# A change to a kernel

A Trainium2 kernel in raw Bass for eight cores. Each change is traced through the code before it is run; then its result is given, and at the end why.

## The inputs

From the reference program:

~~~python
D_MODEL = 1024
BATCH = 4
SEQ = 8192
DEPTH = 1
HEAD_DIM = 64
ATTN_HEADS = 8
KV_HEADS = 2
Q_PER_KV = ATTN_HEADS // KV_HEADS
WINDOW = 128
BLOCK = 128
ATTN_WIDTH = ATTN_HEADS * HEAD_DIM
KV_WIDTH = KV_HEADS * HEAD_DIM
POOL_WINDOWS = (2, 4, 8, 16)
POOL_GROUPS = len(POOL_WINDOWS)
POOL_WIDTH = D_MODEL - ATTN_WIDTH
POOL_GROUP_DIM = POOL_WIDTH // POOL_GROUPS
MIX_WIDTH = ATTN_WIDTH + POOL_WIDTH
IN_WIDTH = ATTN_WIDTH + 2 * KV_WIDTH + POOL_WIDTH
D_FF = ((8 * D_MODEL // 3 + 127) // 128) * 128
N_MOD = 9
ALPHA = (2.0 * DEPTH) ** 0.25
BETA = (8.0 * DEPTH) ** -0.25
LN_EPS = 1e-5
NEG_INF = -1e30
kernel_name = "hybrid_swa_sink_pool_macaron_deepnorm_adaln"
def setup_inputs(seed: int = 0) -> dict:
    key = jax.random.key(seed)
    ks = jax.random.split(key, 24)
    L, D, F = DEPTH, D_MODEL, D_FF
    nrm = lambda k, shape, s: jax.random.normal(k, shape, jnp.float32) * s
    col_scale = jnp.concatenate([
        jnp.ones((ATTN_WIDTH + KV_WIDTH,), jnp.float32),
        jnp.full((KV_WIDTH + POOL_WIDTH,), BETA, jnp.float32)])
    return {
        "x": nrm(ks[0], (BATCH, SEQ, D), 1.0),
        "c": nrm(ks[1], (BATCH, D), 1.0),
        "w_ada": nrm(ks[2], (L, D, N_MOD * D), 0.5 * D ** -0.5),
        "b_ada": nrm(ks[3], (L, N_MOD * D), 0.02),
        "ffn1_w_gate": nrm(ks[4], (L, D, F), D ** -0.5),
        "ffn1_w_up": nrm(ks[5], (L, D, F), BETA * D ** -0.5),
        "ffn1_w_down": nrm(ks[6], (L, F, D), BETA * F ** -0.5),
        "ln1_g": 1.0 + nrm(ks[7], (L, D), 0.02),
        "ln1_b": nrm(ks[8], (L, D), 0.02),
        "w_in": nrm(ks[9], (L, D, IN_WIDTH), D ** -0.5) * col_scale,
        "attn_sinks": nrm(ks[10], (L, ATTN_HEADS), 0.5),
        "pool_w_mix": nrm(ks[11], (L, POOL_GROUPS, POOL_GROUP_DIM, POOL_GROUP_DIM), POOL_GROUP_DIM ** -0.5),
        "pool_scale": 1.0 + nrm(ks[12], (L, POOL_WIDTH), 0.1),
        "w_out": nrm(ks[13], (L, MIX_WIDTH, D), BETA * MIX_WIDTH ** -0.5),
        "ln2_g": 1.0 + nrm(ks[14], (L, D), 0.02),
        "ln2_b": nrm(ks[15], (L, D), 0.02),
        "ffn2_w_gate": nrm(ks[16], (L, D, F), D ** -0.5),
        "ffn2_w_up": nrm(ks[17], (L, D, F), BETA * D ** -0.5),
        "ffn2_w_down": nrm(ks[18], (L, F, D), BETA * F ** -0.5),
        "ln3_g": 1.0 + nrm(ks[19], (L, D), 0.02),
        "ln3_b": nrm(ks[20], (L, D), 0.02),
    }
~~~

## The kernel

This version passes the check below. Parts that the changes do not touch are left out, as marked.

~~~python
import numpy as np
import ml_dtypes
from contextlib import ExitStack
import concourse.bass as bass
import concourse.mybir as mybir
from concourse.bass_utils import run_bass_kernel_spmd
F32 = mybir.dt.float32
BF16 = mybir.dt.bfloat16
U16 = mybir.dt.uint16
ALU = mybir.AluOpType
AF = mybir.ActivationFunctionType
AX = mybir.AxisListType
D = 1024
FF = 2816
NFC = 22
NGRP = 11
# ... lines 17 to 20 left out
ALPHA = 2.0 ** 0.25
LN_EPS = 1e-5
# ... lines 23 to 27 left out
    def __init__(self, name, lo=None, hi=None):
        self.name = name
        self.lo, self.hi = lo, hi
# ... lines 31 to 34 left out
class Op:
    __slots__ = ("eng", "fn", "reads", "writes", "dur", "dma", "nbytes", "waits", "lag", "soft")
    def __init__(self, eng, fn, reads=(), writes=(), dur=0.1, dma=None, nbytes=0, waits=(), lag=0.0):
        self.lag = lag
        self.soft = 0.0
        self.eng, self.fn, self.dur, self.dma, self.nbytes, self.waits = eng, fn, dur, dma, nbytes, waits
        self.reads, self.writes = reads, writes
class Prog:
# ... lines 43 to 53 left out
        self.bufs = []
    def new_sem(self, name):
        self.sems[name] = self.es.enter_context(self.nc.semaphore(name))
        self.dcnt[name] = 0
        return name
    def buf(self, name, lo=None, hi=None):
        b = Buf(name, lo, hi)
        if lo is not None:
            b.over = [o for o in self.bufs if o.lo < hi and lo < o.hi]
            for o in b.over:
                o.over = list(o.over) + [b]
            self.bufs.append(b)
        return b
    def needs(self, op):
        need = {}
        def add(ev):
            if ev is not None and need.get(ev[0], 0) < ev[1]:
                need[ev[0]] = ev[1]
# ... lines 72 to 98 left out
    def emit(self, op):
        t = self.start(op)
        eng = op.eng
# ... lines 102 to 104 left out
        for k, v in self.needs(op).items():
            if k == eng and eng == "pe":
                continue
            if self.waited[eng].get(k, 0) >= v:
                continue
            self.waited[eng][k] = v
            wl.append((k, v))
        if op.dma is not None:
            self.dcnt[op.dma] += 16
            ev = (op.dma, self.dcnt[op.dma])
            if eng == "pool":
                if len(self.sw) >= 16:
                    t = max(t, self.sw[-16])
                self.free_at[eng] = t + 0.9
            else:
# ... lines 120 to 126 stand in the diff
        else:
            self.cnt[eng] += 1
            ev = (eng, self.cnt[eng])
            self.free_at[eng] = t + op.dur
# ... lines 131 to 139 left out
    def flush(self, block):
        qs, sems = self.q, self.sems
        def mk(eng):
            def body(e):
                for wl, fn, ev in qs[eng]:
                    for k, v in wl:
                        e.wait_ge(sems[k], v)
                    ins = fn(e)
                    ins.then_inc(sems[ev[0]], 1 if ev[0] in ENG else 16)
# ... lines 149 to 154 left out
class Ring:
    gives = 0
    def __init__(self, items):
        self.free = list(items)
    def take(self):
        return self.free.pop(0) if self.free else None
    def give(self, x):
        self.free.append(x)
        Ring.gives += 1
class Sched:
    def __init__(self, P):
        self.P = P
        self.live = []
        self.flags = set()
        self.last = None
    def spawn(self, gen, prio):
        self.live.append([gen, None, prio])
        Ring.gives += 1
    def run(self):
        P = self.P
# ... lines 175 to 205 left out
            except StopIteration:
                self.live.remove(s)
def build_program():
    nc = bass.Bass("TRN2", target_bir_lowering=False)
# ... lines 210 to 220 stand in the diff
    w_in = din("w_in_l", [8, 128, 1280])
    sinks_d = din("sinks_b", [128, 8])
    wmix_d = din("pool_w_mix", [4, 128, 128])
    pscale_d = din("pool_scale_p", [128, 4])
# ... lines 225 to 234 left out
    scr_wmo = nc.dram_tensor("scr_wmo", [128, 4, D], BF16).ap()
    scr_x1 = nc.dram_tensor("scr_x1", [TOK_IN, D], F32).ap()
    with ExitStack() as es:
        P = Prog(nc, es)
        S = Sched(P)
        flags = S.flags
        arena = es.enter_context(nc.sbuf_tensor("t_arena", [128, 207872 // 2], BF16))
        def view(lo, shape, dt=BF16):
# ... lines 243 to 245 left out
            nb = n * (4 if dt == F32 else 2)
# ... lines 247 to 254 left out
        class Tile:
            def __init__(self, name, lo, shape, dt=BF16):
                n = 1
                for s in shape:
                    n *= s
                self.ap = view(lo, shape, dt)
                self.buf = P.buf(name, lo, lo + n * (4 if dt == F32 else 2))
                self.name = name
                self.sem_name = None
                self.ring = None
            def sem(self):
                if self.sem_name is None:
                    self.sem_name = P.new_sem("d_" + self.name)
                return self.sem_name
        def sb(name, shape, dt=F32):
            return es.enter_context(nc.sbuf_tensor("t_" + name, list(shape), dt))
        G, W, A0, A1 = 0, 90112, 135168, 152064
        H0, H1, X0, N0, L0 = 168960, 175104, 181248, 193536, 199680
        ident = sb("ident_bf", [128, 128], BF16)
        masks = sb("masks", [128, 3, 128], BF16)
        negf = sb("negf", [128, 128])
        negsink = sb("negsink", [128, 8])
        sinkt = sb("sinkt", [128, 8])
# ... lines 278 to 295 stand in the diff
                self.f = ps[i]
                self.h = ps[i][:].bitcast(BF16)
                self.buf = P.buf(f"ps{i}")
                self.buf.one = True
        banks = [Bank(i) for i in range(8)]
        FB = Ring(banks[0:4])
        XB = Ring(banks[4:8])
        def take(ring):
            while True:
                x = ring.take()
                if x is not None:
                    return x
                yield None
        def until(*keys):
            while not all(k in flags for k in keys):
                yield None
# ... lines 312 to 314 left out
        XR = Ring(xs1)
        NR = Ring([Tile(f"n2b{i}", N0 + i * 2048, [1024]) for i in range(3)])
        def dmaq(eng, out, in_, tile_sem, reads=(), writes=(), nbytes=0, waits=()):
            return Op(eng, lambda e: e.dma_start(out=out, in_=in_), reads, writes, 0.1, tile_sem, nbytes, waits)
        def mm_n(n):
            return max(n / 2400.0, 0.065)
# ... lines 321 to 328 left out
        hTs = [HT("hT0", H0), HT("hT1", H1)]
        aTs = [AT("aT0", A0), AT("aT1", A1)]
        def ln_stats(src, B_src, eps):
            st, B_st = yield from take(st_ring)
# ... lines 333 to 337 left out
            yield Op("pool", lambda e: e.tensor_tensor(out=st[:, 14:15], in0=st[:, 14:15], in1=mhalf[:, 0:1], op=ALU.pow),
                     [B_st, B_mh], [B_st], 1.0)
            yield Op("dve", lambda e: e.tensor_scalar(out=st[:, 15:16], in0=st[:, 12:13], scalar1=st[:, 14:15], scalar2=-1.0,
                                                      op0=ALU.mult, op1=ALU.mult), [B_st], [B_st], 0.21)
            return st, B_st
# ... lines 343 to 349 stand in the diff
            else:
                x = keep
            st, B_st = yield from ln_stats(x.ap, x.buf, LN_EPS)
            while not n2:
# ... lines 354 to 360 stand in the diff
            kc = kcs
            out, src = hT.ap[:, kc, 0:T], bk.h[:, j * 384:j * 384 + T]
            sc, bi = msc[:, 2 * mi + 1, kc:kc + 1], msc[:, 2 * mi, kc:kc + 1]
            rd = [bk.buf, B_msc[2 * mi], B_msc[2 * mi + 1]]
# ... lines 365 to 373 left out
        def transposes(n2s, hT, mi, tag, prio):
            T = len(n2s) * 128
            for r in range(4):
                bk = yield from take(XB)
                def tr(e, r=r, bk=bk):
                    for j in range(2):
                        for b, n2 in enumerate(n2s):
                            ins = e.transpose(out=bk.h[:, j * 384 + b * 128:j * 384 + (b + 1) * 128],
# ... lines 382 to 391 left out
        def load_block(dram, gb, rd=()):
            def mk(x):
                return dmaq("sp", x.ap, dram[gb * 128:(gb + 1) * 128, :], x.sem(), rd, [x.buf], 524288)
            return mk
        def take_n2(k, box):
# ... lines 397 to 400 left out
                b.append(n2)
            Ring.gives += 1
            return n2s
        def pre_ffn1(t, hT, gate=()):
# ... lines 405 to 415 stand in the diff
            yield Op("act", lambda e: e.activation(out=sg[:, 0:T], in_=bg.f[:, 0:T], func=AF.Silu), [bg.buf], [B_sg], 0.19 + T / 1200)
            FB.give(bg)
            yield Op("dve", lambda e: e.tensor_tensor(out=aT.ap[:, fc, 0:T], in0=bu.f[:, 0:T], in1=sg[:, 0:T], op=ALU.mult),
                     [bu.buf, B_sg], [aT.bufs[fc]], (T + 130) / 960)
            FB.give(bu)
            sg_ring.give((sg, B_sg))
            flags.add(key)
        def ffn_mm(bk, w, gu, s2, hT, T):
            def mm(e):
                for kc in range(8):
# ... lines 426 to 442 stand in the diff
            st, B_st = yield from ln_stats(x.ap, x.buf, eps)
            yield act_affine(x.ap, x.ap, st, [x.buf, B_st], [x.buf])
            st_ring.give((st, B_st))
            yield Op("dve", lambda e: e.tensor_tensor(out=x.ap, in0=x.ap, in1=lnt[0].ap, op=ALU.mult), [x.buf, lnt[0].buf], [x.buf], 1.23)
# ... lines 447 to 461 left out
        def load_ln(lnt, i, gate=()):
            yield from until(*gate)
            for k, src in enumerate((lng_d[i], lnb_d[i])):
                yield dmaq("sp", lnt[k].ap, src.partition_broadcast(128), lnt[k].sem(), (), [lnt[k].buf], 524288)
        def add_evac(bk, x, h, key, ring=None):
# ... lines 467 to 470 left out
        def res_load(load, box, ring=None):
# ... lines 472 to 477 left out
        def down_first(aT):
            boxes = [[] for _ in range(3)]
            bks = []
# ... lines 481 to 483 left out
            for fc in range(NFC):
# ... lines 485 to 487 left out
                def mm(e, fc=fc):
                    for b in range(3):
                        for h in range(2):
                            ins = e.matmul(bks[2 * b + h][0].f[:], lhsT=aT.ap[:, fc, b * 128:(b + 1) * 128],
                                           rhs=wd1[fc].ap[:, h * 512:(h + 1) * 512], start=(fc == 0), stop=(fc == NFC - 1))
                    return ins
                yield Op("pe", mm, [aT.bufs[fc], wd1[fc].buf], [b[0].buf for b in bks], 6 * mm_n(512))
            for b in range(3):
# ... lines 496 to 499 left out
                def store(x, gb=b):
                    return dmaq("sp", scr_x1[gb * 128:(gb + 1) * 128, :], x.ap, x.sem(), [x.buf], [B_x1[gb]], 524288)
                S.spawn(after(ln_tail(boxes[b][0], ln1, EPS_POST, ("x1", b), store), ("ev1", 0, b, 0), ("ev1", 0, b, 1)), 1)
            flags.add(("S0", "down", 0))
        def down1(t, aT, tag):
            for b in range(3):
                gb = 3 * t + b
                box = []
                S.spawn(res_load(load_block(x_c, gb), box, XH if tag == "S9" and b == 1 else XR), 2)
                for h in range(2):
                    bk = yield from take(FB)
                    for part in range(2):
                        def mm(e, part=part, h=h, bk=bk, b=b):
                            for fc in range(part * 11, part * 11 + 11):
                                ins = e.matmul(bk.f[:], lhsT=aT.ap[:, fc, b * 128:(b + 1) * 128], rhs=wd1[fc].ap[:, h * 512:(h + 1) * 512],
                                               start=(fc == 0), stop=(fc == NFC - 1))
                            return ins
# ... lines 517 to 521 left out
                def store(x, gb=gb):
                    return dmaq("sp", scr_x1[gb * 128:(gb + 1) * 128, :], x.ap, x.sem(), [x.buf], [B_x1[gb]], 524288)
                S.spawn(after(ln_tail(box[0], ln1, EPS_POST, ("x1", gb), store), ("ev1", t, b, 0), ("ev1", t, b, 1)), 1)
# ... lines 525 to 633 stand in the diff
                if WST[k] < 0:
                    xs = x
                elif WST[k] in WST[:k]:
# ... lines 637 to 639 left out
            XR.give(xs)
            flags.add("wd1_all")
        def fold_one1(k, x):
# ... lines 643 to 659 stand in the diff
            yield dmaq("pool", wmixb.ap, wmix_d.rearrange("g c d -> c g d"), wmixb.sem(), (), [wmixb.buf], 262144)
            bk = yield from take(XB)
            def tr(e):
                for g in range(4):
                    ins = e.transpose(out=bk.h[:, g * 128:(g + 1) * 128], in_=wmixb.ap[:, g, :], identity=ident[:])
                return ins
            yield Op("pe", tr, [wmixb.buf, B_const], [bk.buf], 0.3)
            yield Op("act", lambda e: e.activation(out=wmixT.ap.rearrange("p g n -> p (g n)"), in_=bk.h[:, 0:512], func=AF.Copy),
                     [bk.buf], [wmixT.buf], 0.6)
            XB.give(bk)
# ... lines 670 to 712 stand in the diff
            flags.add(f"wd2_{ln}")
        d2_evs = {}
        lanes = [(P.buf(f"lane{i}"), P.new_sem(f"d_lane{i}")) for i in range(2)]
        def casts():
            yield from until(("S0", "down", 1))
            jobs = []
            for i in range(5):
                c = slice(i * 256, (i + 1) * 256)
                jobs.append((scr_win[:, :, c].rearrange("p k n -> k p n"), w_in[:, :, c], 1 << 20, None))
            for j in range(NGRP):
                jobs.append((scr_gu[j].rearrange("p k g n -> k p (g n)"), wgu_d[1][j], 1 << 21, j))
            t0 = max(P.free_at.values())
            for i, (dst, src, nb, j) in enumerate(jobs):
                op = dmaq("pool", dst, src, lanes[i % 2][1], (), [], nb)
                op.soft = t0
                t0 += nb / 90e3
                yield op
                cast_evs.setdefault(j, []).append(S.last)
            flags.add("casts")
        cast_evs = {}
        def p1_main():
# ... lines 734 to 739 left out
            for t in range(2, 9):
                yield from until(("t1", t, "hT"))
                yield from gateup1([(hTs[0], aTs[0])], ("T", t))
                if t < 8:
                    S.spawn(pre_ffn1(t + 1, hTs[0]), 2)
                else:
                    S.spawn(pre_ffn1(9, hTs[0]), 2)
# ... lines 747 to 762 stand in the diff
                    bu = yield from take(FB)
                    yield ffn_mm(bu, w, 1, fc % 2, hT, 384)
# ... lines 765 to 775 stand in the diff
        S.spawn(bg_work(), 3)
        S.spawn(casts(), 3)
        win = Tile("win", G, [8, 1280])
# ... lines 779 to 803 left out
        def p2_setup():
            yield from until(("S9", "slot", 2), "bg", "casts")
            evw = cast_evs[None]
            yield dmaq("sp", win.ap, scr_win, win.sem(), (), [win.buf], 2621440, tuple(evw))
# ... lines 808 to 812 left out
            yield dmaq("sp", woa.ap, scr_woa, woa.sem(), [B_woa], [woa.buf], 1048576)
            yield dmaq("sp", wmo.ap, scr_wmo, wmo.sem(), [B_wmo], [wmo.buf], 1048576)
            yield dmaq("sp", amat.ap, amat_d, amat.sem(), (), [amat.buf], 524288)
# ... lines 816 to 823 left out
        def stream2():
            yield from until(("S9", "gu"), "casts", "bg")
            for t in range(NT2):
                for j in range(NGRP):
                    w = yield from take(WR)
                    yield dmaq("sp", w.ap, scr_gu[j].rearrange("p a b c -> p (a b c)"), w.sem(), (), [w.buf], 1048576,
# ... lines 830 to 832 left out
                for h in range(2):
                    for s in range(3):
                        n = 8 if s < 2 else 6
                        w = yield from take(WR)
                        yield dmaq("sp", w.ap[:, 0:n * 512], scr_d[h, s][:, 0:n, :].rearrange("p a b -> p (a b)"), w.sem(),
# ... lines 838 to 843 left out
        def m_pre(t, blocks, gate):
            yield from until(*gate)
            box = [[] for _ in blocks]
# ... lines 847 to 868 left out
                    def mm(e, c=c, bk=bk):
                        for kc in range(8):
                            ins = e.matmul(bk.f[:, 0:T], lhsT=win.ap[:, kc, c * 128:(c + 1) * 128], rhs=hTm.ap[:, kc, 0:T],
                                           start=(kc == 0), stop=(kc == 7))
                        return ins
# ... lines 874 to 907 left out
        def att_block(t, b, gb, par):
# ... lines 909 to 911 left out
            E = yield from take(Et)
# ... lines 913 to 918 left out
                def mm(e, half=half, bks=bks):
                    for ci in range(2):
                        for kv in range(2):
                            ins = e.matmul(bks[kv].f[:, ci * 256:(ci + 1) * 256], lhsT=qT.ap[kv * 64:(kv + 1) * 64, 2 * half + ci, b * 128:(b + 1) * 128],
                                           rhs=kT[par].ap[kv * 64:(kv + 1) * 64, b:b + 2, :].rearrange("p a n -> p (a n)"), start=True, stop=True)
                    return ins
# ... lines 925 to 1054 left out
        def c_main():
            yield from until("p2mem")
            S.spawn(c_pre(0, ()), 1)
            for t in range(NT2):
# ... lines 1059 to 1070 left out
                            def mm(e, bk=bk, gu=gu, s2=s2, wv=wv, T=T):
                                for kc in range(8):
                                    ins = e.matmul(bk.f[:, 0:T], lhsT=wv[:, kc, gu, s2 * 128:(s2 + 1) * 128], rhs=hTc.ap[:, kc, 0:T],
                                                   start=(kc == 0), stop=(kc == 7))
                                return ins
# ... lines 1076 to 1082 left out
                for h in range(2):
# ... lines 1084 to 1087 left out
                    for b, gb in enumerate(blocks):
                        bk = yield from take(FB)
                        for s in range(3):
                            n = 8 if s < 2 else 6
                            def mm(e, s=s, n=n, bk=bk, b=b, wv=wvs[s]):
                                for i in range(n):
                                    fc = s * 8 + i
                                    ins = e.matmul(bk.f[:], lhsT=aT2.ap[:, fc, b * 128:(b + 1) * 128], rhs=wv[:, i, :], start=(fc == 0),
                                                   stop=(fc == NFC - 1))
                                return ins
# ... lines 1098 to 1101 left out
                        if h == 1:
                            def store(x, gb=gb):
                                return dmaq("sp", out_c[(gb - 1) * 128:gb * 128, :], x.ap, x.sem(), [x.buf], [], 524288)
# ... lines 1105 to 1128 left out
def _consts():
    ident = np.eye(128, dtype=np.float32)
# ... lines 1131 to 1146 left out
            for tpp in range(max(t - w + 1, 0), t + 1):
                a_first[1, g, tpp, t] += 1.0 / cnt
            a_first[1, g, t, t] -= 1.0
    return ident, masks, neg, a_gen, a_first
# ... lines 1151 to 1156 stand in the diff
    f32 = lambda a: np.ascontiguousarray(np.asarray(a, dtype=np.float32))
    x = f32(x)
    c = f32(c)
    if "nc" not in _NC_CACHE:
        _NC_CACHE["nc"] = build_program()
    nc = _NC_CACHE["nc"]
    ident, masks, neg, a_gen, a_first = _consts()
    bf = ml_dtypes.bfloat16
    w_in_p = f32(w_in[0])
    w_in_p = np.concatenate([w_in_p[:, :512].reshape(D, 2, 4, 64).transpose(0, 2, 1, 3).reshape(D, 512), w_in_p[:, 512:]], axis=1)
    w_out_p = f32(w_out[0])
# ... lines 1168 to 1176 stand in the diff
        "ln2_g": f32(ln2_g[0]).reshape(1, -1), "ln2_b": f32(ln2_b[0]).reshape(1, -1),
        "ln3_g": f32(ln3_g[0]).reshape(1, -1), "ln3_b": f32(ln3_b[0]).reshape(1, -1),
        "w_in_l": np.ascontiguousarray(w_in_p).reshape(8, 128, 1280), "w_out_l": w_out_p,
        "sinks_b": np.ascontiguousarray(np.broadcast_to(f32(attn_sinks[0]).reshape(1, 8), (128, 8))),
# ... lines 1181 to 1184 left out
    in_maps = []
    for core in range(8):
        b, half = core // 2, core % 2
        own = x[b, half * TOK_OWN:(half + 1) * TOK_OWN]
# ... lines 1189 to 1195 stand in the diff
        m["amat"] = np.ascontiguousarray(am.transpose(1, 0, 2)).astype(bf)
        in_maps.append(m)
    if _NC_CACHE.get("maps_only"):
        return in_maps
# ... lines 1200 to 1205 left out
~~~

## The check

Each version is built for the chip and then run in the instruction-level simulator with its race detector on. The run must end, and the outputs must be finite and agree with the reference within bounds. A version can fail by a data race, a semaphore race, a deadlock, NaN or inf, wrong values, a read of memory that it has not written, or a refusal by the build. The simulator fills memory that was never written with NaN and refuses most reads of bytes that still belong to an earlier tile.

## Change 1, to the kernel above

~~~diff
--- before.py
+++ after.py
@@ -120,7 +120,7 @@
                 self.free_at[eng] = t + 0.4
             t0 = max(self.dma_at[eng], t)
             busy = any(self.dma_at[o] > t0 for o in ENG if o != eng)
-            self.dma_at[eng] = t0 + op.nbytes / (150e3 if busy else 285e3)
+            self.dma_at[eng] = t0 + op.nbytes / (150e3 if busy else 285e3 if eng == "pool" else 340e3)
             self.fin[ev] = self.dma_at[eng] + 2.5
             if eng == "pool":
                 self.sw.append(self.fin[ev])
@@ -210,11 +210,10 @@
     def din(name, shape, dt=F32):
         return nc.dram_tensor(name, list(shape), dt, kind="ExternalInput").ap()
     x_c = din("x_c", [TOK_IN, D])
-    c_c = din("c_c", [128, 8])
-    w_ada = din("w_ada_l", [9, 8, 128, D])
-    b_ada_r = din("b_ada_r", [9, D])
+    c_row = din("c_row", [1, D])
+    w_adat = din("w_ada_t", [9, 8, 128, D])
     b_ada = din("b_ada_p", [128, 72])
-    wgu_d = [din("ffn1_w_gu", [NGRP, 8, 128, 512]), din("ffn2_w_gu", [NGRP, 8, 128, 512])]
+    wgu_d = [din("ffn1_w_gu", [NGRP, 4, 128, 1024]), din("ffn2_w_gu", [NGRP, 8, 128, 512])]
     wdn = [din("ffn1_w_down", [FF, D]), din("ffn2_w_down", [FF, D])]
     lng_d = [din("ln1_g", [1, D]), din("ln2_g", [1, D]), din("ln3_g", [1, D])]
     lnb_d = [din("ln1_b", [1, D]), din("ln2_b", [1, D]), din("ln3_b", [1, D])]
@@ -278,18 +277,18 @@
         msc = sb("msc", [128, 6, 8])
         biasp = sb("biasp", [128, 72])
         pscale = sb("pscale", [128, 4])
-        ct = sb("ct", [128, 8])
-        csb = sb("csb", [128, 8], BF16)
+        gcol = sb("gcol", [128, 8])
+        ghl = sb("ghl", [128, 2, 8], BF16)
         mhalf = sb("mhalf", [128, 4])
         NST = 8
         stt = sb("stt", [128, NST, 16])
         sgt = sb("sg", [128, 2, 384], BF16)
         att_s = sb("att_s", [128, 2, 4, 8])
         print("sbuf bytes remaining/partition:", nc.sbuf_bytes_remaining)
-        B_const, B_cs, B_mh = P.buf("const"), P.buf("cs"), P.buf("mhalf")
+        B_const, B_mh, B_gcol, B_ghl = P.buf("const"), P.buf("mhalf"), P.buf("gcol"), P.buf("ghl")
         B_msc = [P.buf(f"msc{i}") for i in range(6)]
         B_sink = P.buf("sink")
-        s_const, s_ct, B_ct = P.new_sem("d_const"), P.new_sem("d_ct"), P.buf("ct")
+        s_const = P.new_sem("d_const")
         ps = [es.enter_context(nc.psum_tensor(f"ps{i}", [128, 512], F32)) for i in range(8)]
         class Bank:
             def __init__(self, i):
@@ -343,7 +342,7 @@
         def act_affine(out, src, st, reads, writes, dur=1.24):
             return Op("act", lambda e: e.activation(out=out, in_=src, func=AF.Identity, scale=st[:, 14:15], bias=st[:, 15:16]),
                       reads, writes, dur)
-        def mod_block(load, n2, key, keep=None):
+        def mod_block(load, n2, key, keep=None, back=False):
             if keep is None:
                 x = yield from take(XR)
                 yield load(x)
@@ -354,7 +353,7 @@
                 yield None
             yield act_affine(n2[0].ap, x.ap, st, [x.buf, B_st], [n2[0].buf])
             st_ring.give((st, B_st))
-            if keep is None:
+            if keep is None or back:
                 XR.give(x)
             flags.add(key)
         def hT_evac(bk, kcs, T, hT, mi, key, j, r):
@@ -405,11 +404,15 @@
             yield from until("mh", *gate)
             box = [[] for _ in range(3)]
             for i in range(3):
-                S.spawn(mod_block(load_block(x_c, 3 * t + i), box[i], ("n1", t, i)), 2)
+                if t < 2:
+                    S.spawn(mod_block(None, box[i], ("n1", t, i), keep=x_first[3 * t + i], back=True), 2)
+                else:
+                    S.spawn(mod_block(load_block(x_c, 3 * t + i), box[i], ("n1", t, i)), 2)
             n2s = yield from take_n2(3, box)
             yield from until(*[("n1", t, i) for i in range(3)])
             yield from transposes(n2s, hT, 0, ("t1", t), 2)
         wgu = [Tile(f"wgu{j}", G + j * 8192, [8, 2, 256]) for j in range(NGRP)]
+        wguq = [[P.buf(f"wgu{j}_{q}", G + j * 8192 + q * 2048, G + (j + 1) * 8192 - (3 - q) * 2048) for q in range(4)] for j in range(NGRP)]
         wd1 = [Tile(f"wd{k}", W + k * 2048, [1024]) for k in range(NFC)]
         def silu_evac(fc, bg, bu, aT, T, key):
             sg, B_sg = yield from take(sg_ring)
@@ -426,17 +429,24 @@
                     ins = e.matmul(bk.f[:, 0:T], lhsT=w.ap[:, kc, gu, s2 * 128:(s2 + 1) * 128], rhs=hT.ap[:, kc, 0:T],
                                    start=(kc == 0), stop=(kc == 7))
                 return ins
-            return Op("pe", mm, [w.buf] + hT.bufs, [bk.buf], 8 * mm_n(T))
+            return Op("pe", mm, wguq[wgu.index(w)] + hT.bufs, [bk.buf], 8 * mm_n(T))
         def gateup1(pairs, tag):
-            for fc in range(NFC):
-                w = wgu[fc // 2]
+            lag = 6 * (len(pairs) - 1)
+            for step in range(NFC + lag):
                 for q, (hT, aT) in enumerate(pairs):
+                    fc = step - lag * q
+                    if not 0 <= fc < NFC:
+                        continue
+                    w = wgu[fc // 2]
+                    if len(pairs) > 1:
+                        yield from until(("t1", 9 + q, "hT"))
                     bg = yield from take(FB)
                     yield ffn_mm(bg, w, 0, fc % 2, hT, 384)
                     bu = yield from take(FB)
                     yield ffn_mm(bu, w, 1, fc % 2, hT, 384)
                     S.spawn(silu_evac(fc, bg, bu, aT, 384, (tag, "aT", q, fc)), 0)
-                if fc % 2 == 1:
+                fc = step - lag
+                if fc >= 0 and fc % 2 == 1:
                     flags.add((tag, "slot", fc // 2))
             flags.add((tag, "gu"))
         def ln_tail(x, lnt, eps, key, store=None):
@@ -525,109 +535,117 @@
             flags.add((tag, "down", t))
         def load_small():
             yield Op("dve", lambda e: e.memset(mhalf[:], -0.5), [], [B_mh], 0.1)
+            yield Op("dve", lambda e: e.memset(msc[:], 0.0), [], B_msc, 0.1)
+            yield Op("dve", lambda e: e.memset(gcol[:], 0.0), [], [B_gcol], 0.1)
             flags.add("mh")
-            yield dmaq("act", ct[:], c_c, s_ct, (), [B_ct], 4096)
             lst = [(biasp[:], b_ada), (ident[:], ident_d), (masks[:], masks_d), (negf[:], negf_d), (sinkt[:], sinks_d),
                    (pscale[:], pscale_d)]
+            yield dmaq("act", csr0.ap, c_row.partition_broadcast(128), csr0.sem(), (), [csr0.buf], 524288)
             for i, (dst, src) in enumerate(lst):
                 yield dmaq("act", dst, src, s_const, (), [], 4096)
             B_const.last_w = (s_const, P.dcnt[s_const])
-            flags.add("small")
+            yield Op("act", lambda e: e.activation(out=csr0.ap, in_=csr0.ap, func=AF.Silu), [csr0.buf], [csr0.buf], 2.6)
+            flags.add("csr0")
             yield Op("dve", lambda e: e.tensor_scalar_mul(out=negsink[:], in0=sinkt[:], scalar1=-1.0), [B_const], [B_sink], 0.1)
-        def cs_gen():
-            yield from until("small")
-            yield Op("act", lambda e: e.activation(out=csb[:], in_=ct[:], func=AF.Silu), [B_ct], [B_cs], 1.5)
-            flags.add("cs")
-        ada0 = [Tile(f"ada0_{k}", A0 + k * 4096, [2, 1024]) for k in range(8)]
+        csr0 = Tile("csr0", L0 + 4096, [1024], F32)
+        ada0 = [Tile(f"ada0_{lo}_{k}", lo + k * 4096, [1024], F32) for lo in (A0, A1) for k in range(4)] + \
+               [Tile(f"ada0_{8 + k}", G + 16384 + k * 4096, [1024], F32) for k in range(8)]
+        x_first = []
+        def mod_dot(t, csr, out, B_out, lag=0.0):
+            return Op("dve", lambda e: e.scalar_tensor_tensor(out=t.ap, in0=t.ap, scalar=1.0, in1=csr.ap, op0=ALU.mult, op1=ALU.mult,
+                                                              accum_out=out), [t.buf, csr.buf, B_out], [t.buf, B_out], 1.28, lag=lag)
+        def mod_bias(sec, slot):
+            out, bi = msc[:, slot, :], biasp[:, sec * 8:sec * 8 + 8]
+            if slot % 2 == 0:
+                return Op("dve", lambda e: e.tensor_tensor(out=out, in0=out, in1=bi, op=ALU.add), [B_msc[slot], B_const], [B_msc[slot]], 0.17)
+            return Op("dve", lambda e: e.scalar_tensor_tensor(out=out, in0=out, scalar=1.0, in1=bi, op0=ALU.add, op1=ALU.add),
+                      [B_msc[slot], B_const], [B_msc[slot]], 0.17)
+        def ada_load(t, sec, j):
+            return dmaq("sp", t.ap, w_adat[sec][j], t.sem(), (), [t.buf], 524288)
+        def first_loads():
+            for i in range(3):
+                x = XR.take()
+                yield load_block(x_c, i)(x)
+                x_first.append(x)
+            flags.add("x0")
+            S.spawn(pre_ffn1(0, hTs[0]), 1)
+            S.spawn(ada_first(), 1)
+            for i in range(16):
+                yield ada_load(ada0[i], i // 8, i % 8)
+                if i in (8, 10, 12, 14):
+                    yield from gu_piece(0, (i - 8) // 2)
+                flags.add(("ada0", i))
+            for j in range(1, NGRP):
+                if j == 2:
+                    for i in range(3):
+                        x = yield from take(XR)
+                        yield load_block(x_c, 3 + i)(x)
+                        x_first.append(x)
+                    S.spawn(pre_ffn1(1, hTs[1]), 2)
+                for q in range(4):
+                    yield from gu_piece(j, q)
+                if j == 8:
+                    flags.add("gu1_some")
+            flags.add("gu1_all")
         def ada_first():
-            bk = yield from take(FB)
-            for i in range(8):
-                t = ada0[i]
-                yield dmaq("pool", t.ap, w_ada[i // 4][2 * (i % 4):2 * (i % 4) + 2].rearrange("k p n -> p k n"), t.sem(), (), [t.buf], 1048576)
-            flags.add("ada0_loads")
-            yield from until("cs")
-            for i in range(8):
-                def mm(e, i=i):
-                    for k in range(2):
-                        kc = 2 * (i % 4) + k
-                        for d in range(8):
-                            c = (i // 4) * 8 + d
-                            ins = e.matmul(bk.f[:, c:c + 1], lhsT=ada0[i].ap[:, k, d * 128:(d + 1) * 128], rhs=csb[:, kc:kc + 1],
-                                           start=(i == 0 and k == 0 and d == 0), stop=(i == 7 and k == 1 and d == 7), skip_group_check=True)
+            yield from until("csr0")
+            for i in range(16):
+                yield from until(("ada0", i))
+                yield mod_dot(ada0[i], csr0, msc[:, i // 8, i % 8:i % 8 + 1], B_msc[i // 8])
+                if i % 8 == 7:
+                    yield mod_bias(i // 8, i // 8)
+        gst = Ring([Tile(f"gst{k}", W + k * 4096, [1024], F32) for k in range(8)])
+        def gu_piece(j, q):
+            st = yield from take(gst)
+            yield dmaq("sp", st.ap, wgu_d[0][j, q], st.sem(), (), [st.buf], 524288)
+            S.spawn(gu_cast(st, j, q), 2)
+        def gu_cast(st, j, q):
+            out = wgu[j].ap[:, 2 * q:2 * q + 2].rearrange("p k g n -> p (k g n)")
+            if j > 0 and q % 2 == 1:
+                yield Op("dve", lambda e: e.tensor_copy(out=out, in_=st.ap), [st.buf], [wguq[j][q]], 0.75, lag=3.0)
+            else:
+                yield Op("act", lambda e: e.activation(out=out, in_=st.ap, func=AF.Copy), [st.buf], [wguq[j][q]], 1.24, lag=3.0 if j else 0.0)
+            gst.give(st)
+        def gate_row(sec, gate, gate_tile, scale):
+            yield Op("dve", lambda e: e.tensor_tensor(out=gcol[:], in0=gcol[:], in1=biasp[:, sec * 8:sec * 8 + 8], op=ALU.add),
+                     [B_gcol, B_const], [B_gcol], 0.17)
+            yield Op("dve", lambda e: e.tensor_copy(out=ghl[:, 0, :], in_=gcol[:]), [B_gcol], [B_ghl], 0.15)
+            yield Op("dve", lambda e: e.tensor_tensor(out=ghl[:, 1, :], in0=gcol[:], in1=ghl[:, 0, :], op=ALU.subtract), [B_gcol, B_ghl], [B_ghl], 0.17)
+            yield Op("dve", lambda e: e.memset(gcol[:], 0.0), [], [B_gcol], 0.1)
+            for h in range(2):
+                bk = yield from take(XB)
+                def mm(e, h=h, bk=bk):
+                    for j in range(4):
+                        for i in range(2):
+                            ins = e.matmul(bk.f[:, j * 128:(j + 1) * 128], lhsT=ghl[:, i, 4 * h + j:4 * h + j + 1].to_broadcast([128, 128]), rhs=ident[:],
+                                           start=(i == 0), stop=(i == 1))
                     return ins
-                yield Op("pe", mm, [ada0[i].buf, B_cs], [bk.buf], 16 * 0.04)
-            for k in range(2):
-                yield ada_out(bk, 8 * k, k, k)
-            FB.give(bk)
-            flags.add("ada0")
-        def ada_out(bk, col, sec, slot):
-            if slot % 2 == 0:
-                return Op("dve", lambda e: e.tensor_tensor(out=msc[:, slot, :], in0=bk.f[:, col:col + 8], in1=biasp[:, sec * 8:sec * 8 + 8],
-                                                           op=ALU.add), [bk.buf, B_const], [B_msc[slot]], 0.15)
-            return Op("dve", lambda e: e.scalar_tensor_tensor(out=msc[:, slot, :], in0=bk.f[:, col:col + 8], scalar=1.0,
-                                                              in1=biasp[:, sec * 8:sec * 8 + 8], op0=ALU.add, op1=ALU.add),
-                      [bk.buf, B_const], [B_msc[slot]], 0.15)
-        def ada_section(sec, stages, slot=None, gate=None, gate_tile=None, lag=15.0, loaded=False):
-            bks = []
-            for h in range(1 if gate is None else 2):
-                bks.append((yield from take(XB)))
-            bk = bks[0]
+                yield Op("pe", mm, [B_ghl, B_const], [bk.buf], 0.6)
+                yield Op("act", lambda e, h=h, bk=bk: e.activation(out=gate_tile.ap[:, h * 512:(h + 1) * 512], in_=bk.f[:], func=AF.Copy, scale=scale),
+                         [bk.buf], [gate_tile.buf], 0.6)
+                XB.give(bk)
+            flags.add(("gate", gate))
+        def ada_dots(sec, stages, csr, outs, B_out, lag, free=()):
             n = len(stages)
-            def ld(kc):
-                t = stages[kc % n]
-                return dmaq("pool", t.ap, w_ada[sec][kc], t.sem(), (), [t.buf], 524288)
-            for kc in range(0 if loaded else min(n, 8)):
-                yield ld(kc)
-            for kc in range(8):
-                t = stages[kc % n]
-                def mm(e, kc=kc, t=t):
-                    if gate is not None:
-                        for h in range(2):
-                            ins = e.matmul(bks[h].f[:], lhsT=csb[:, kc:kc + 1].to_broadcast([128, 128]), rhs=t.ap[:, h * 512:(h + 1) * 512],
-                                           start=(kc == 0), stop=(kc == 7))
-                        return ins
-                    for d in range(8):
-                        ins = e.matmul(bk.f[:, d:d + 1], lhsT=t.ap[:, d * 128:(d + 1) * 128], rhs=csb[:, kc:kc + 1],
-                                       start=(kc == 0 and d == 0), stop=(kc == 7 and d == 7), skip_group_check=True)
-                    return ins
-                yield Op("pe", mm, [t.buf, B_cs], [b.buf for b in bks], 8 * 0.04 if gate is None else 0.43, lag=lag)
-                if kc + n < 8:
-                    yield ld(kc + n)
-            if gate is None:
-                yield ada_out(bk, 0, sec, slot)
-                XB.give(bk)
-                flags.add(("msc", slot))
-            else:
-                yield dmaq("sp", gate_tile.ap, b_ada_r[sec:sec + 1, :].partition_broadcast(128), gate_tile.sem(), (), [gate_tile.buf], 524288)
-                for h in range(2):
-                    hs = slice(h * 512, (h + 1) * 512)
-                    yield Op("dve", lambda e, h=h, hs=hs: e.tensor_tensor(out=gate_tile.ap[:, hs], in0=bks[h].f[:], in1=gate_tile.ap[:, hs], op=ALU.add),
-                             [bks[h].buf, gate_tile.buf], [gate_tile.buf], 0.69)
-                    XB.give(bks[h])
-                flags.add(("gate", gate))
-        def fold_op(out, src, gt, scale, rd, wr, lag=10.0):
-            return Op("dve", lambda e: e.scalar_tensor_tensor(out=out, in0=src, scalar=scale, in1=gt.ap, op0=ALU.mult, op1=ALU.mult),
-                      rd, wr, 1.25, lag=lag)
-        g1stage = [Tile(f"g1s{k}", W + 22528 + k * 2048, [1024]) for k in range(8)]
+            for j in range(min(n, 8)):
+                yield ada_load(stages[j], sec, j)
+            for j in range(8):
+                yield mod_dot(stages[j % n], csr, outs[:, j:j + 1], B_out, lag)
+                if j + n < 8:
+                    yield ada_load(stages[j % n], sec, j + n)
+        def fold_op(out, src, gt, rd, wr, lag=10.0, eng="dve"):
+            return Op(eng, lambda e: e.tensor_tensor(out=out, in0=src, in1=gt.ap, op=ALU.mult), rd, wr, 1.25 if eng == "dve" else 2.4, lag=lag)
+        g1stage = [Tile(f"g1s{k}", W + 32768 + k * 4096, [1024], F32) for k in range(3)]
         gate1 = Tile("gate1", L0, [1024], F32)
         wst = [Tile(f"wst{i}", W + 24576 + i * 4096, [1024], F32) for i in range(5)] + [Tile("wst5", L0 + 4096, [1024], F32)]
         WST = (0, 1, 2, 3, 4, 0, 1, 2, 3, 4, 0, 1, 2, 1, 3, 2, 4, 3, 5, 4, -1, 5)
-        def gu_load(j):
-            return dmaq("pool", wgu[j].ap.rearrange("p k g n -> p k (g n)"), wgu_d[0][j].rearrange("k p n -> p k n"), wgu[j].sem(), (), [wgu[j].buf], 2097152)
-        def load_gu1():
-            yield from until("ada0_loads")
-            for j in range(NGRP):
-                if j == 7:
-                    flags.add("gu1_some")
-                    yield from until("g1loads")
-                yield gu_load(j)
         def fold_wd1():
-            yield from until("gu1_some", "cs")
-            for kc in range(8):
-                t = g1stage[kc]
-                yield dmaq("pool", t.ap, w_ada[2][kc], t.sem(), (), [t.buf], 524288)
-            flags.add("g1loads")
-            yield from ada_section(2, g1stage, gate=0, gate_tile=gate1, lag=3.0, loaded=True)
+            yield from until("gu1_some")
+            yield from ada_dots(2, g1stage, csr0, gcol, B_gcol, 2.0)
+            yield from gate_row(2, 0, gate1, 0.5 / ALPHA)
+            yield from until("gu1_all")
+            while len(gst.free) < 8:
+                yield None
             xs = None
             for k in range(NFC):
                 x = wst[WST[k]] if WST[k] >= 0 else (yield from take(XR))
@@ -643,17 +661,18 @@
             yield dmaq("sp", x.ap, wdn[0][k * 128:(k + 1) * 128, :], x.sem(), (), [x.buf], 524288)
             if k > 0:
                 yield from until(("wd1", k - 1))
-            yield fold_op(wd1[k].ap, x.ap, gate1, 0.5 / ALPHA, [x.buf, gate1.buf], [wd1[k].buf], 0.0)
+            yield fold_op(wd1[k].ap, x.ap, gate1, [x.buf, gate1.buf], [wd1[k].buf], 0.0, "pool" if k % 3 == 2 else "dve")
             flags.add(("wd1", k))
-        adas = [Tile(f"adas{k}", A1 + k * 2048, [1024]) for k in range(3)]
-        gateb = Tile("gateb", A1 + 6144, [1024], F32)
-        fst = Tile("fst", A1 + 10240, [1024], F32)
+        csr1 = Tile("csr1", A1, [1024])
+        adas = [Tile(f"adas{k}", A1 + 2048 + k * 4096, [1024], F32) for k in range(2)]
+        gateb = Tile("gateb", A1 + 10240, [1024], F32)
         fout = Tile("fout", A1 + 14336, [1024])
-        fst2 = Tile("fst2", A1, [1024], F32)
-        fout2 = Tile("fout2", H1 + 4096, [1024])
-        wmixb = Tile("wmixb", H1, [4, 128])
-        wmixT = Tile("wmixT", H1 + 1024, [4, 128])
-        wmoo = Tile("wmoo", H1 + 2048, [1024])
+        fst = Tile("fst", H1, [1024], F32)
+        wmixb = Tile("wmixb", H1 + 4096, [4, 128])
+        wmixT = Tile("wmixT", H1 + 5120, [4, 128])
+        dlane = [(Tile("dl0", A1, [1024], F32), Tile("do0", A1 + 4096, [1024])),
+                 (Tile("dl1", A1 + 6144, [1024], F32), fout),
+                 (fst, Tile("do2", H1 + 4096, [1024]))]
         B_woa, B_wmo, B_win = P.buf("scr_woa"), P.buf("scr_wmo"), P.buf("scr_win")
         B_d2, B_gu2 = P.buf("scr_d2"), [P.buf(f"scr_gu{j}") for j in range(NGRP)]
         def wmix_prep():
@@ -670,43 +689,51 @@
         def fold_wout():
             for c in range(4):
                 yield dmaq("sp", fst.ap, w_out[c], fst.sem(), (), [fst.buf], 524288)
-                yield fold_op(fout.ap, fst.ap, gateb, 1.0 / ALPHA, [fst.buf, gateb.buf], [fout.buf])
+                yield fold_op(fout.ap, fst.ap, gateb, [fst.buf, gateb.buf], [fout.buf], 6.0)
                 yield dmaq("sp", scr_woa[:, c, :], fout.ap, fout.sem(), [fout.buf], [], 262144)
                 B_woa.last_w = S.last
             for g in range(4):
                 yield dmaq("sp", fst.ap, w_out[4 + g], fst.sem(), (), [fst.buf], 524288)
-                yield Op("dve", lambda e, g=g: e.tensor_scalar(out=fst.ap, in0=fst.ap, scalar1=pscale[:, g:g + 1], scalar2=1.0 / ALPHA,
-                                                               op0=ALU.mult, op1=ALU.mult), [fst.buf, B_const], [fst.buf], 0.7, lag=10.0)
-                yield fold_op(fout.ap, fst.ap, gateb, 1.0, [fst.buf, gateb.buf], [fout.buf])
+                yield Op("dve", lambda e, g=g: e.tensor_scalar_mul(out=fst.ap, in0=fst.ap, scalar1=pscale[:, g:g + 1]), [fst.buf, B_const], [fst.buf], 0.75, lag=6.0)
+                yield fold_op(fout.ap, fst.ap, gateb, [fst.buf, gateb.buf], [fout.buf], 6.0)
+                bks = []
                 for h in range(2):
                     bk = yield from take(XB)
                     yield Op("pe", lambda e, g=g, h=h, bk=bk: e.matmul(bk.f[:], lhsT=wmixT.ap[:, g, :], rhs=fout.ap[:, h * 512:(h + 1) * 512],
                                                                        start=True, stop=True), [wmixT.buf, fout.buf], [bk.buf], 0.3, lag=4.0)
-                    yield Op("act", lambda e, h=h, bk=bk: e.activation(out=wmoo.ap[:, h * 512:(h + 1) * 512], in_=bk.f[:], func=AF.Copy),
-                             [bk.buf], [wmoo.buf], 0.6)
+                    bks.append(bk)
+                for h, bk in enumerate(bks):
+                    yield Op("act", lambda e, h=h, bk=bk: e.activation(out=fout.ap[:, h * 512:(h + 1) * 512], in_=bk.f[:], func=AF.Copy),
+                             [bk.buf], [fout.buf], 0.6)
                     XB.give(bk)
-                yield dmaq("sp", scr_wmo[:, g, :], wmoo.ap, wmoo.sem(), [wmoo.buf], [], 262144)
+                yield dmaq("sp", scr_wmo[:, g, :], fout.ap, fout.sem(), [fout.buf], [], 262144)
                 B_wmo.last_w = S.last
             flags.add("wout")
         def bg_work():
             yield from until(("S0", "down", 1))
+            yield dmaq("pool", csr1.ap, c_row.partition_broadcast(128), csr1.sem(), (), [csr1.buf], 524288)
             yield from wmix_prep()
-            yield from ada_section(5, adas, gate=1, gate_tile=gateb)
+            yield Op("act", lambda e: e.activation(out=csr1.ap, in_=csr1.ap, func=AF.Silu), [csr1.buf], [csr1.buf], 1.24, lag=5.0)
+            yield from ada_dots(5, adas, csr1, gcol, B_gcol, 6.0)
+            yield from gate_row(5, 1, gateb, 1.0 / ALPHA)
             S.spawn(fold_wout(), 3)
             for sec, slot in ((3, 2), (4, 3), (6, 4), (7, 5)):
-                yield from ada_section(sec, adas, slot=slot)
+                yield from ada_dots(sec, adas, csr1, msc[:, slot, :], B_msc[slot], 6.0)
+                yield mod_bias(sec, slot)
+                flags.add(("msc", slot))
+            yield from ada_dots(8, adas, csr1, gcol, B_gcol, 6.0)
             yield from until("wout")
-            yield from ada_section(8, adas, gate=2, gate_tile=gateb)
+            yield from gate_row(8, 2, gateb, 0.25 / ALPHA)
             flags.add("ada_done")
-            for ln in range(2):
+            for ln in range(3):
                 S.spawn(fold_wd2(ln), 3)
-            yield from until("wd2_0", "wd2_1")
+            yield from until("wd2_0", "wd2_1", "wd2_2")
             flags.add("bg")
         def fold_wd2(ln):
-            fs, fo = ((fst, fout), (fst2, fout2))[ln]
-            for k in range(ln, NFC, 2):
+            fs, fo = dlane[ln]
+            for k in range(ln, NFC, 3):
                 yield dmaq("sp", fs.ap, wdn[1][k * 128:(k + 1) * 128, :], fs.sem(), (), [fs.buf], 524288)
-                yield fold_op(fo.ap, fs.ap, gateb, 0.25 / ALPHA, [fs.buf, gateb.buf], [fo.buf], 6.0)
+                yield fold_op(fo.ap, fs.ap, gateb, [fs.buf, gateb.buf], [fo.buf], 6.0)
                 yield dmaq("sp", scr_d[:, k // 8, :, k % 8, :].rearrange("h p n -> p h n"), fo.ap.rearrange("p (h n) -> p h n", n=512),
                            fo.sem(), [fo.buf], [], 262144)
                 d2_evs[ln] = S.last
@@ -747,16 +774,19 @@
                     S.spawn(pre_ffn1(10, hTs[1], ("bg", ("t1", 9, "hT"))), 2)
                 yield from until((("T", t), "aT", 0, 21))
                 yield from down1(t, aTs[0], ("T", t))
-            yield from until(("t1", 9, "hT"), ("t1", 10, "hT"), "bg")
+            yield from until(("t1", 9, "hT"), "bg")
             yield from gateup1([(hTs[0], aTs[0]), (hTs[1], aTs[1])], "S9")
             yield from until(("S9", "aT", 0, 21), ("S9", "aT", 1, 21))
             for t in (9, 10):
                 yield from down1(t, aTs[t - 9], "S9")
             flags.add("p1")
         def gateup1_gated(pairs, tag, _):
-            for fc in range(NFC):
-                w = wgu[fc // 2]
+            for step in range(NFC + 4):
                 for q, (hT, aT) in enumerate(pairs):
+                    fc = step - 4 * q
+                    if not 0 <= fc < NFC:
+                        continue
+                    w = wgu[fc // 2]
                     yield from until(("t1", q, "hT"))
                     bg = yield from take(FB)
                     yield ffn_mm(bg, w, 0, fc % 2, hT, 384)
@@ -765,11 +795,7 @@
                     S.spawn(silu_evac(fc, bg, bu, aT, 384, (tag, "aT", q, fc)), 0)
             flags.add((tag, "gu"))
         S.spawn(load_small(), 0)
-        S.spawn(cs_gen(), 0)
-        S.spawn(pre_ffn1(0, hTs[0]), 1)
-        S.spawn(pre_ffn1(1, hTs[1]), 2)
-        S.spawn(ada_first(), 1)
-        S.spawn(load_gu1(), 2)
+        S.spawn(first_loads(), 1)
         S.spawn(fold_wd1(), 3)
         S.spawn(load_ln(ln1, 0, ("wd1_all",)), 2)
         S.spawn(p1_main(), 4)
@@ -1151,6 +1177,9 @@
 def gu_layout(g, u):
     v = np.stack([g.reshape(8, 128, NGRP, 256), u.reshape(8, 128, NGRP, 256)], axis=3)
     return np.ascontiguousarray(v.transpose(2, 0, 1, 3, 4)).reshape(NGRP, 8, 128, 512)
+def gu_pieces(g, u):
+    v = gu_layout(g, u).reshape(NGRP, 4, 2, 128, 512)
+    return np.ascontiguousarray(v.transpose(0, 1, 3, 2, 4)).reshape(NGRP, 4, 128, 1024)
 def kernel(x, c, w_ada, b_ada, ffn1_w_gate, ffn1_w_up, ffn1_w_down, ln1_g, ln1_b,
            w_in, attn_sinks, pool_w_mix, pool_scale, w_out, ln2_g, ln2_b,
            ffn2_w_gate, ffn2_w_up, ffn2_w_down, ln3_g, ln3_b):
@@ -1168,9 +1197,9 @@
     w_out_p = np.concatenate([w_out_p[:512].reshape(2, 4, 64, D).transpose(1, 0, 2, 3).reshape(512, D), w_out_p[512:]], axis=0)
     w_out_p = np.ascontiguousarray(w_out_p).reshape(8, 128, D)
     shared = {
-        "w_ada_l": np.ascontiguousarray(f32(w_ada[0]).reshape(8, 128, 9, D).transpose(2, 0, 1, 3)), "b_ada_r": f32(b_ada[0]).reshape(9, D),
+        "w_ada_t": np.ascontiguousarray(f32(w_ada[0]).reshape(D, 9, 8, 128).transpose(1, 2, 3, 0)),
         "b_ada_p": np.ascontiguousarray(f32(b_ada[0]).reshape(72, 128).T),
-        "ffn1_w_gu": gu_layout(f32(ffn1_w_gate[0]), f32(ffn1_w_up[0])), "ffn2_w_gu": gu_layout(f32(ffn2_w_gate[0]), f32(ffn2_w_up[0])),
+        "ffn1_w_gu": gu_pieces(f32(ffn1_w_gate[0]), f32(ffn1_w_up[0])), "ffn2_w_gu": gu_layout(f32(ffn2_w_gate[0]), f32(ffn2_w_up[0])),
         "ffn1_w_down": f32(ffn1_w_down[0]),
         "ffn2_w_down": f32(ffn2_w_down[0]),
         "ln1_g": f32(ln1_g[0]).reshape(1, -1), "ln1_b": f32(ln1_b[0]).reshape(1, -1),
@@ -1189,7 +1218,7 @@
         halo = x[b, TOK_OWN - 128:TOK_OWN] if half == 1 else x[b, 0:128]
         m = dict(shared)
         m["x_c"] = np.ascontiguousarray(np.concatenate([halo, own], axis=0))
-        m["c_c"] = np.ascontiguousarray(c[b].reshape(8, 128).T)
+        m["c_row"] = np.ascontiguousarray(c[b].reshape(1, D))
         m["neg_first"] = neg if half == 0 else np.zeros((128, 128), np.float32)
         af = a_first if half == 0 else a_gen
         am = np.concatenate([af.reshape(8, 128, 128), a_gen.reshape(8, 128, 128)], axis=0)
~~~

### Trace

1. The diff, in order.
   - `emit`: only the modelled DMA rate.
   - DRAM inputs: `c_row`, `w_ada_t`, and ffn1 gate/up in four pieces per group.
   - SBUF: `gcol` and `ghl` replace `ct` and `csb`; `B_gcol` and `B_ghl` are new.
   - `mod_block(back=)`: returns kept x tiles to `XR`.
   - `pre_ffn1`: t < 2 reads `x_first`.
   - `wguq`: quarter buffers of wgu, now read by `ffn_mm`.
   - `gateup1`: pair 1 lags by 6 chunks.
   - `load_small`: memsets of `msc` and `gcol`, and the load and Silu of `csr0`.
   - Modulation: DVE dots with `accum_out` replace matmuls.
   - ffn1 weights: fp32 staging in `gst`, then ACT/DVE casts.
   - `gate_row`: the row is made with identity matmuls, scale included.
   - Folds: plain multiplies, some on Pool.
   - Background tiles at A1 and H1 are laid out anew; wd2 folds get three lanes.
   - S9 drops its early wait on t1/10; S0 is staggered by 4.
   - The host arrays are repacked.

2. Space. After the 207872-byte arena the small tensors are: ident 256, masks 768, negf 512, negsink 32, sinkt 32, msc 192, biasp 288, pscale 16, gcol 32, ghl 32, mhalf 16, stt 512, sg 1536, att_s 256. Their sum is 4480. The total is 212352, and about 212384 if small ones are rounded up to 32. The Trainium skill's SBUF page gives about 208 KiB usable, 212992 bytes. It fits, and growth is only 16 bytes.

3. Semaphores. Tile semaphores dropped: ada0 8, wgu 11, g1s 8, adas 3, the two gate tiles, wmoo, fst2, fout2, ct: 36. Added: csr0, ada0 16, gst 8, g1s 3, adas 2, csr1, dl0, do0, dl1, do2: 35. The number does not grow.

4. Quarter buffers. For j=0, q=0: G+0 to G+8192-6144 = G+2048. For q=3: 6144 to 8192. For j=10, q=3 the end is 90112 = W. `out = wgu[j].ap[:, 2 * q:2 * q + 2]` covers 2·2·256·2 = 2048 bytes, so each cast writes exactly its `wguq`. `ffn_mm` reads all four. `buf` links overlaps both ways, so later users of G such as `win` see these buffers.

5. Host layout. `gu_pieces` makes [NGRP, 4, 128, 2, 512]: kc within the pair, then gate/up, then column, matching `"p k g n -> p (k g n)"`. `w_ada_t[sec][j][p][k]` is w[k, sec·1024 + j·128 + p]; its dot with silu(c) is column j of `msc`. `biasp` uses the same split.

6. Early memory. ada0 0..3 lie at A0 (16384 of 16896 bytes), 4..7 at A1, and 8..15 at G+16384..49152, which is wgu2..wgu5. Can a cast into wgu2 be issued before the dot that reads ada0_8? The sp queue carries all 16 ada loads, then x tiles and pieces of j=1 before j=2. `gst` has 8 slots, so j=2 also waits for earlier casts to be emitted. A dot is modelled at 1.28 against a load of 524288/340e3 = 1.54, so dots come earlier if the scheduler goes by start time. Once emitted in that order, the overlap list makes the cast wait. The choice rule (lines 175 to 205) is left out.

7. `msc` at the first use. `memset(msc[:], 0.0)` writes all six `B_msc`, then eight dots and a bias follow per section. Could `hT_evac` for t=0 be emitted after the memset and before the bias? It reads `B_msc[0]` and `B_msc[1]`. The string flag "ada0" is also gone, replaced by tuples `("ada0", i)`. No printed line waits on the string. The old code faced the same need, since x arrives long before the ada matmuls. What held the evacuation there lies in lines 365 to 373, 382 to 391 or the scheduler, all left out. A hold on the string flag would hang, and one on the first write would let zeros through. This stays the main open risk.

8. x ring. `first_loads` takes three tiles. `mod_block(..., back=True)` gives each back after its affine, a step that does not depend on `msc`. At j=2 the same generator takes three again and spawns `pre_ffn1(1)`. Flag "mh" comes from `load_small`, which waits for nothing here. No cycle appears.

9. `gst` and W. gst fills W..W+32768; g1s fills W+32768..W+45056, disjoint. The folds start after `gu1_all` and `while len(gst.free) < 8`, so all casts have been emitted before wst or wd1 reuse those bytes. `csr0` shares L0+4096 with wst5; its last dot precedes the folds in the same generator.

10. `gate_row`. `gcol` goes to a bf16 high part and residual in `ghl`. For h=0, j=0, two matmuls into columns 0..127, start then stop; j=1 uses 128..255. A start clears bits for the bank, but by the Trainium skill's PSUM page not the data, and the earlier group is complete. Each output is ghl[n] summed over hi and lo. ACT multiplies by the scale the old folds held: 0.5/ALPHA, 1/ALPHA, 0.25/ALPHA. `gcol` is zeroed again before the next section, with `B_gcol` in the writes.

11. Engine legality. Pool's `fold_op` has only SBUF operands. The cast to bf16 `csr1` is issued from Pool, as the skill's DMA page requires. `csr0` stays fp32 on the ACT queue. Dots work in place on equal patterns.

12. Background memory. csr1 A1..+2048, adas +2048..+10240, gateb +10240..+14336, fout +14336..+16384. fst H1..+4096, wmixb +4096..+5120, wmixT +5120..+6144 = X0. In `fold_wout`, g=0: both matmuls read `fout` before either ACT copy writes it, and the store reads `fout` last. Section 8 dots fill `gcol` while `gateb` is in use, but `gate_row(8)` follows "wout". Lanes overwrite csr1 and adas after all dots, and none touches `gateb`. Lanes k = 0,3..21; 1,4..19; 2,5..20 cover all 22.

13. S9. lag = 6, steps 0..27. Step 0 runs pair 0 only; step 6 runs fc 6, and then fc 0 after `("t1", 10, "hT")`; step 27 runs pair 1 with fc 21. Slot flags use step-6, so slot 0 is set at step 7, after pair 1 finished fc 1. `pre_ffn1(10)` is gated by "bg" and t1/9, neither of which depends on this loop. S0: steps 0..25 with lag 4, all 22 chunks for both.

14. Weighing. The printed lines cover layout, overlaps, rings and scales. The riskiest new access is the first `hT_evac` read of zeroed `msc`; its hold is in lines left out, so wrong values or a hang would be the alternatives. For the wgu2 reuse, the overlap list together with load order closes it if the scheduler goes by start time. The forecast is a narrow pass.

Verdict before the run: it passes the check (chance of passing: 60 in 100).

### Result

The version failed with a semaphore race.

~~~text
SemaphoreRace: SP (I-26678) waits for semaphore $106 d_lane0 >= 112, which can be met by Pool (I-25418) (incremented it to 112) and also by Pool (I-25436) (incremented it to 128): on hardware the wait may pass after either.
~~~

## Trying a fix

SP (I-26678) waits for d_lane0 >= 112. Pool (I-25418) brings it to 112, Pool (I-25436) to 128. In `casts`, lane 0 carries i = 0, 2, 4 and so on at 16 each: i = 12 (j = 7) ends at 112, i = 14 (j = 9) at 128. The cast DMA names no buffer and no wait, so both can be in flight and i = 14's early increments can complete 112. The change moved the modulation loads from Pool to `ada_load` on SP; waits tied to those loads had likely separated the casts. A repair must order each lane's next DMA after its previous completion. Waiting for event i - 2 supplies that on both lanes, whichever reader waits, without new semaphores. The `fout` stores are already separated by the next write's wait.

~~~diff
--- before.py
+++ after.py
@@ -750,9 +750,11 @@
                 jobs.append((scr_gu[j].rearrange("p k g n -> k p (g n)"), wgu_d[1][j], 1 << 21, j))
             t0 = max(P.free_at.values())
+            evs = []
             for i, (dst, src, nb, j) in enumerate(jobs):
-                op = dmaq("pool", dst, src, lanes[i % 2][1], (), [], nb)
+                op = dmaq("pool", dst, src, lanes[i % 2][1], (), [], nb, tuple(evs[i - 2:i - 1]) if i > 1 else ())
                 op.soft = t0
                 t0 += nb / 90e3
                 yield op
+                evs.append(S.last)
                 cast_evs.setdefault(j, []).append(S.last)
             flags.add("casts")
~~~

Pool passes d_lane0 >= 96 before i = 12 and >= 112 before i = 14, so the increment to 128 follows all that SP's wait counts; lane 1 is alike. The casts depend on no engine's results, so the waits cannot close a cycle, and SBUF and semaphore totals stay. The waits can shift the left-out scheduler's order. A fault hidden behind this one, such as a left-out reader of the three `d2_evs` entries, remains the larger risk. Chance of passing: 83 in 100.

The patched version passed the check.

The run confirms that waiting for event `i - 2` cures the race: on both lanes Pool sees one cast land before it issues the next. The word "must" in the try is too strict: a later increment is also safe when it is ordered after the wait itself, and a semaphore for each cast, or a wait for the lane's last count, would serve too. The run does not prove the guess about the waits tied to the old Pool loads, nor was the patched version run on a chip. At most one cast per lane is now in flight, and later Pool work, such as the `ALU.pow` in `ln_stats`, queues behind the wait. The rest of the change stays.

## Why change 1 failed

The rule comes from the Trainium skill's DMA page: a DMA's 16 is up to 16 separate +1 writes, and two DMAs in flight on one semaphore can fill each other's count. An increment that a wait did not count is safe when it is ordered after the wait or after the increments that the wait counted. The flag "casts" orders only emission.

The lane lines also stand in the passing kernel. There Pool also carried 48 `ada_section` loads in `bg_work`, six sections of eight. Likely their waits ordered the casts; the printed lines do not prove it.

The page reports stale partitions on trn2 from this pattern, so the wait can pass on a chip before the data has landed, though this kernel was not run on one.

The trace in hindsight. Step 3 stopped short. Its counts ("36", "35") and its close, "The number does not grow", are right, but it never asked which semaphores are shared by DMAs in flight. No step visited `casts`, whose lines were unchanged. Steps 5 and 12 covered the new layouts and tiles but not that `ada_load` is `dmaq("sp", ...)` where `ld` was `dmaq("pool", ...)`, which strips traffic and waits from the queue the casts share. Step 6 did see that "the sp queue carries all 16 ada loads", but used it for the order of casts and dots, not for what Pool had lost.

Printed code was enough to raise the alarm: 16 jobs, `lanes[i % 2][1]`, empty reads and writes, and an SP reader in `p2_setup` given the events in `cast_evs`.

Step 7 called the `msc` read and the dropped string flag "the main open risk", and step 6 left the wgu2 reuse partly open. The patched version has the same lines in both places and passes the check, so neither made it fail. Step 14's "narrow pass" rested on memory overlaps and rings, not on the counts of DMA semaphores.

To carry over. When a change moves DMAs or their waits off a queue, recheck the unchanged DMAs left on it: for every semaphore with several DMAs, and for every wait on it, check that each increment which the wait does not count is ordered after the increments that it counts or after the wait itself; a wait that counts all the DMAs leaves none to check.
